# A change to a kernel

A Trainium2 kernel in raw Bass. Each change is traced through the code before it is run; then its result is given, and at the end why.

## The inputs

From the reference program:

~~~python
D_MODEL = 1024
BATCH = 1
SEQ = 512
DEPTH = 1
DEC_BATCH = 8
DEC_SEQ = 4
PAST_LEN = 2048
PAGE_SIZE = 128
HEAD_DIM = 64
HEADS_PER_GROUP = 8
DIL_GROUPS = ((128, 1), (512, 4), (2048, 16))
N_DIL = len(DIL_GROUPS)
N_ATTN_HEADS = N_DIL * HEADS_PER_GROUP
ATTN_WIDTH = N_ATTN_HEADS * HEAD_DIM
ATTN_OUT = HEADS_PER_GROUP * HEAD_DIM
ROT_DIM = HEAD_DIM // 4
ROPE_THETA = 500000.0
QUERY_BLOCK = 128
CONV_WIDTH = D_MODEL
CONV_K = 3
N_EXPERT_GROUPS = 4
EXPERTS_PER_GROUP = 4
TOP_K_IN_GROUP = 2
D_EXPERT = 512
RMS_EPS = 1e-6
IN_COLS = 3 * CONV_WIDTH + 3 * ATTN_WIDTH + 2 * D_MODEL
kernel_name = 'hybrid_conv_dilattn_hmoe_step'
~~~

The reference program's inputs, by name, type and shape:

~~~text
x_prompt: float32 [1, 512, 1024]
x_sample: float32 [8, 4, 1024]
cache_k1: float32 [1, 8, 128, 8, 64]
cache_v1: float32 [1, 8, 128, 8, 64]
cache_k2: float32 [1, 8, 512, 8, 64]
cache_v2: float32 [1, 8, 512, 8, 64]
cache_k3: float32 [1, 8, 2048, 8, 64]
cache_v3: float32 [1, 8, 2048, 8, 64]
state_conv: float32 [1, 8, 2, 1024]
c_prompt: float32 [1, 1024]
c_sample: float32 [8, 1024]
norm1_g: float32 [1, 1024]
norm2_g: float32 [1, 1024]
normf_g: float32 [1024]
w_ada: float32 [1, 1024, 6144]
b_ada: float32 [1, 6144]
w_in: float32 [1, 1024, 9728]
conv_w: float32 [1, 3, 1024]
w_conv_out: float32 [1, 1024, 1024]
w_attn_out: float32 [1, 512, 1024]
w_o: float32 [1, 1024, 1024]
w_rg: float32 [1, 1024, 4]
b_rg: float32 [1, 4]
w_re: float32 [1, 1024, 16]
b_re: float32 [1, 16]
w1: float32 [1, 4, 4, 1024, 512]
w3: float32 [1, 4, 4, 1024, 512]
w2: float32 [1, 4, 4, 512, 1024]
~~~

## The kernel

This version passes the check below. Parts that the changes do not touch are left out, as marked.

~~~python
from contextlib import ExitStack
import concourse.bass as bass
from concourse import mybir
F32 = mybir.dt.float32
F32R = mybir.dt.float32r
BF16 = mybir.dt.bfloat16
U16 = mybir.dt.uint16
I32 = mybir.dt.int32
ALU = mybir.AluOpType
ACT = mybir.ActivationFunctionType
AX = mybir.AxisListType
P = 128
D = 1024
KC = D // P
SEQ = 512
DEC_B, DEC_T = 8, 4
NS = DEC_B * DEC_T
NT = SEQ + NS
HALF = NT // 2
TILES = SEQ // P
# ... lines 21 to 23 left out
AC = HEADS * HD // P
WINDOWS = (128, 512, 2048)
# ... lines 26 to 32 left out
MAX_PAIRS = (MAX_TILES + 1) // 2
XTILES = 2 * MAX_PAIRS + 1
TABLE = 32
COUNT_STEPS = -(-NT // TS) - 1
COL_Q = 3 * D
COL_GC = COL_Q + 3 * GROUPS * AC * P
COL_GA = COL_GC + D
B_P = 9 * AC
A_P = 3 * KC
C_P = 4 * KC
D_P = KC
A0, C0 = B_P, B_P + A_P
D0 = C0 + C_P
N_P = D0 + D_P
RING = 4
LEAD = 3
BLOCK = 512
# ... lines 50 to 55 stand in the diff
UNITS = 2 * TILES
KEYS_P = SEQ + 2 * P
KEYS_S = 2 * SEQ + P + GROUPS * NS
ROT = 8
def _build(nc, x_prompt, x_sample, cache_k1, cache_v1, cache_k2, cache_v2, cache_k3, cache_v3,
           state_conv, c_prompt, c_sample, norm1_g, norm2_g, normf_g, w_ada, b_ada, w_in, conv_w,
           w_conv_out, w_attn_out, w_o, w_rg, b_rg, w_re, b_re, w1, w3, w2,
           k_ident, k_tri, k_sel, k_small, k_ropec, k_ropes, k_maskp, k_masks,
# ... lines 64 to 68 left out
    x_rows = nc.dram_tensor("x_rows", [XTILES * TS, D], F32, kind="Internal").ap()
# ... lines 70 to 72 left out
    class Region:
        def __init__(self, at):
            self.at = at
        def __call__(self, name, shape, dt=F32):
            n = 2 if dt in (BF16, U16) else 4
            for s in shape[1:]:
                n *= s
            t = nc.alloc_sbuf_tensor_at(name, shape, dt, offset=self.at)
            self.at += -(-n // 32) * 32
            assert self.at <= top, (name, self.at, top)
            return t
    keep = Region(base)
    ident = keep("ident", [P, P])
    small = keep("small", [P, 96])
    fold = keep("fold", [P, 32])
    cT = keep("cT", [P, KC, 32])
    stT = keep("stT", [P, KC, 2 * DEC_B])
    modT = keep("modT", [P, 5 * KC, 9])
    mrow = keep("mrow", [P, BLOCK])
    A1 = keep("A1", [P, KC, 9])
    A2 = keep("A2", [P, KC, 9])
    last2 = keep("last2", [P, KC, 2 + 2 * DEC_B])
    stat = keep("stat", [P, 8])
    rstd = keep("rstd", [P, 8])
    oT_at = keep.at
    oT = keep("oT", [P, AC, NT])
    yb_at = keep.at
    adar = Region(yb_at)("adar", [P, RING, 2, BLOCK])
    yb = keep("yb", [P, KC, NT])
    hHi = keep("hHi", [P, KC, NT], F32R)
    hraw = Region(keep.at)("hraw", [P, KC, NT])
    hLo = keep("hLo", [P, KC, NT], F32R)
    wraw = keep("wraw", [P, RING, KC, P])
    whi = keep("whi", [P, RING, KC, P], F32R)
    wlo = keep("wlo", [P, RING, KC, P], F32R)
    c_region = keep.at
# ... lines 109 to 122 stand in the diff
    maskp = r("maskp", [P, TILES, KEYS_P], U16)
    qT = r("qT", [P, 2, GROUPS, NT])
# ... lines 125 to 133 left out
    nb = r("nb", [P, 2])
    rs = r("rs", [P, 2])
    ri = r("ri", [P, 2])
    rope_at = r.at
# ... lines 138 to 140 left out
    r = Region(rope_at)
# ... lines 142 to 146 left out
    r = Region(keep.at)
    kvr = r("kvr", [P, RING, 4 * HEADS * HD])
    kTs_at = r.at
# ... lines 150 to 152 left out
    pTs_at = r.at
    pTs0 = r("pTs0", [P, 9, P])
    pTn0 = r("pTn0", [GROUPS * NS, P])
    masks = r("masks", [P, 2, KEYS_S], U16)
    sst = r("sst", [P, 2, 4])
    sample_end = r.at
    ltok = Region(pTs_at)("ltok", [2 + 2 * DEC_B, D])
    r = Region(kTs_at)
# ... lines 161 to 165 left out
    assert sample_end <= toks_at
    zrow = Region(top - 2048 - 64)("zrow", [P, 512])
    ybHi = Region(toks_at)("ybHi", [P, KC, NT], F32R)
    ybLo = Region(yb_at)("ybLo", [P, KC, NT], F32R)
    r = Region(c_region)
    mixLo = r("mixLo", [P, KC, NT], F32R)
    x2_at = r.at
# ... lines 173 to 178 left out
    r = Region(x2_at)
    x2 = r("x2", [P, TILES + 1, D])
    tokt = r("tokt", [P, 3, D])
    h2_at = r.at
# ... lines 183 to 197 left out
    sqj_at = r.at
    sqj = r("sqj", [P, TILES + 1, P], BF16)
    lgT = Region(sqj_at)("lgT", [20, 2, P])
    r = Region(h2_at)
    h2 = r("h2", [P, TILES + 1, D])
    lg_at = r.at
# ... lines 204 to 216 left out
    assert r.at <= toks_at
    r = Region(oT_at)
    e1 = r("e1", [P, 2, KC, DE])
    e3 = r("e3", [P, 2, KC, DE])
    e2_at = r.at
    e2 = r("e2", [P, 2, FC, D])
    h2T_at = r.at
    xg = r("xg", [TS, 2, D])
    xgT = r("xgT", [P, 2, KC, TS])
    sil = r("sil", [P, 2, FC, TS])
    hid_at = r.at
    hid = r("hid", [P, 2, FC, TS])
    hidLo = Region(hid_at)("hidLo", [P, 2, FC, TS], F32R)
    yev = r("yev", [TS, 2, D])
    assert r.at <= x2_at
    e2Lo = Region(e2_at)("e2Lo", [P, 2, FC, D], F32R)
    r = Region(h2_at)
    e2Hi = r("e2Hi", [P, FC, D], F32R)
    hidHi = r("hidHi", [P, FC, TS], F32R)
    assert r.at <= lg_at
    r = Region(h2T_at)
    h2T = r("h2T", [P, 2, KC, P])
    gate2 = r("gate2", [P, D])
    adar2 = r("adar2", [P, RING, 2, BLOCK])
    assert r.at <= x2_at
    r = Region(oT_at)
    ya = r("ya", [P, TILES + 1, D])
    yb2 = r("yb2", [P, TILES + 1, D])
    junk3 = r("junk3", [P, D])
    psum = nc.alloc_psum_tensor("psum", [P, 8, 512], F32)
# ... lines 247 to 253 left out
    wgc = win[:, :, COL_GC:COL_GC + D]
    wga = win[:, :, COL_GA:COL_GA + D]
    wo = w_o[0].rearrange("(k p) n -> p k n", p=P)
    w1_v = w1[0].rearrange("g e (k p) f -> (g e) p k f", p=P)
    w3_v = w3[0].rearrange("g e (k p) f -> (g e) p k f", p=P)
# ... lines 259 to 264 stand in the diff
        return wada[:, 2 * j:2 * j + 2, BLOCK * nb:BLOCK * nb + BLOCK]
    def piece_source(m):
        if m < A0:
            c, j = divmod(m, 9)
            g, kv = divmod(j, 3)
            col = COL_Q + GROUPS * AC * P * kv + AC * P * g + P * c
            return win[:, :, col:col + P]
        if m < C0:
            f, j = divmod(m - A0, 3)
            return win[:, :, D * j + P * f:D * j + P * f + P]
        assert m >= D0
        return wo[:, :, P * (m - D0):P * (m - D0) + P]
    def branch_source(j, cols):
        if j == 0:
            return wco[:, :, cols], wraw[:, 0]
        if j == 2:
            return wao[:, :, cols], wraw[:, 2, 0:AC]
        return (wgc if j == 1 else wga)[:, :, cols], wraw[:, j]
    kn_rows = nc.dram_tensor("kn_rows", [GROUPS, NS, AC * P], F32, kind="Internal").ap()
    vn_rows = nc.dram_tensor("vn_rows", [GROUPS, NS, AC * P], F32, kind="Internal").ap()
    SHIFTS = []
    for g in (2, 1):
# ... lines 287 to 289 left out
        for b in range(DEC_B):
            for kv in range(1 if g == 2 else 2):
                for i in range(parts):
                    src = caches[g][kv][0, b, DEC_T + i * n:DEC_T + (i + 1) * n].rearrange("r h d -> (r h d)")
                    dst = sample_kv[g][kv][0, b, i * n:(i + 1) * n].rearrange("r h d -> (r h d)")
                    SHIFTS.append((dst.rearrange("(x y) -> x y", x=64), src.rearrange("(x y) -> x y", x=64)))
    for kv in range(2):
        src = caches[0][kv][0, :, DEC_T:].rearrange("b r h d -> b (r h d)")
# ... lines 298 to 304 stand in the diff
    NEW_COL = 9 * P
    def cache_source(w):
        half, kv, j, g = kv_units[w]
# ... lines 308 to 326 left out
    with ExitStack() as ctx:
        def sem(name):
# ... lines 329 to 336 stand in the diff
        raw_in = [sem(f"raw_in{k}") for k in range(RING)]
        silu_done = sem("silu_done")
        first_T = sem("first_T")
        first_ev = sem("first_ev")
        ada_pe = sem("ada_pe")
# ... lines 342 to 348 left out
        xT_pe = sem("xT_pe")
# ... lines 350 to 355 left out
        lo_done = sem("lo_done")
# ... lines 357 to 381 left out
        o_ev = sem("o_ev")
        cu_done = sem("cu_done")
# ... lines 384 to 390 stand in the diff
        ktr_pe = sem("ktr_pe")
        ktr_act = sem("ktr_act")
# ... lines 393 to 414 left out
        late_in = sem("late_in")
# ... lines 416 to 437 left out
        xz_out = sem("xz_out")
# ... lines 439 to 450 left out
        ye_ev0 = sem("ye_ev0")
        ye_ev1 = sem("ye_ev1")
# ... lines 453 to 459 stand in the diff
        y_out = sem("y_out")
        kn_pe = sem("kn_pe")
# ... lines 462 to 474 left out
        def misc_use(G, part):
# ... lines 476 to 478 left out
            if part == 1:
                return G % 2 == 1 and m in ADA_AT
            return G % 2 == 0 and m - 1 in ADA_AT
        MISC = {(G, q): misc_before(G, q) for G in range(2 * C0) for q in range(3) if misc_use(G, q)}
        MISC_ALL = len(MISC)
        @block.sync
        def _(sp):
# ... lines 486 to 489 left out
            sp.dma_start(rows[48:56, :], norm1_g[0].rearrange("(c p) -> c p", p=P)).then_inc(cst_in, 16)
            sp.dma_start(rows[56:64, :], norm2_g[0].rearrange("(c p) -> c p", p=P)).then_inc(cst_in, 16)
# ... lines 492 to 527 stand in the diff
            for m in range(C0, C0 + RING):
                sp.wait_ge(lo_done, m - RING + 1)
                src, dst = branch_source(m - C0, slice(0, P))
                sp.dma_start(dst, src).then_inc(raw_in[m % RING], 16)
            sp.wait_ge(o_ev, UNITS * AC)
# ... lines 533 to 539 stand in the diff
                    done = 12 * h0 + 3 * j0 + (1, 2, 0).index(g0) + 1
                    if kv0 == 0:
# ... lines 542 to 544 left out
                src = cache_source(w)
                dst = kvr[:, w % RING, 0:kv_tiles(g) * 512]
                if g == 2:
                    dst = dst.rearrange("p (r n) -> p r n", n=512)
                sp.dma_start(dst, src).then_inc(kv_in[w % RING], 16)
            def shift_v3(b, j):
                n = (WINDOWS[2] - DEC_T) // 4
                src = cache_v3[0, b, DEC_T + j * n:DEC_T + (j + 1) * n].rearrange("b r h d -> (b r h d)")
                dst = v3_s[0, b, j * n:(j + 1) * n].rearrange("b r h d -> (b r h d)")
                sp.dma_start(dst.rearrange("(x y) -> x y", x=64), src.rearrange("(x y) -> x y", x=64))\
                    .then_inc(shift_out, 16)
            with sp.Fori(0, KC - 1) as f:
                for j in range(RING):
                    shift_v3(bass.ds(f, 1), j)
                    sp.wait_ge(lo_done, 4 * f + (C0 + j + 1))
                    src, dst = branch_source(j, bass.ds(f * P + P, P))
                    sp.dma_start(dst, src).then_inc(raw_in[j], 16)
            for m in range(D0, N_P):
                sp.wait_ge(lo_done, m - RING + 1)
                sp.dma_start(wraw[:, m % RING], piece_source(m)).then_inc(raw_in[m % RING], 16)
                if m == D0 + RING - 1:
                    sp.wait_ge(grp, 2 * D0)
                    sp.wait_ge(g_lo, 2 * KC)
                    for a in range(TILES):
                        for b in range(4):
                            sp.dma_start(x2[32 * b:32 * b + 32, a, :], xp_v[a, b]).then_inc(xr_in, 16)
                    sp.dma_start(x2[0:NS, TILES, :], xs_v).then_inc(xr_in, 16)
            sp.dma_start(tri[:, :], k_tri).then_inc(late_in, 16)
            sp.dma_start(cst[:, :], k_small).then_inc(late_in, 16)
            sp.dma_start(sel[:, :], k_sel).then_inc(late_in, 16)
            sp.dma_start(wr[:, :, 0:4], w_rg[0].rearrange("(k p) n -> p k n", p=P)).then_inc(late_in, 16)
            sp.dma_start(wr[:, :, 4:20], w_re[0].rearrange("(k p) n -> p k n", p=P)).then_inc(late_in, 16)
            sp.dma_start(br[:, 0:4], b_rg.to_broadcast([P, 4])).then_inc(late_in, 16)
            sp.dma_start(br[:, 4:20], b_re.to_broadcast([P, 16])).then_inc(late_in, 16)
# ... lines 579 to 584 left out
            sp.dma_start(gate2[0:NS, :], b_ada[0:1, 5 * D:6 * D].to_broadcast([NS, D])).then_inc(late_in, 16)
            for j in range(RING):
                sp.dma_start(adar2[:, j], ada_source(ADA_LAST[0], j)).then_inc(ada_in[0], 16)
# ... lines 588 to 590 left out
            sp.wait_ge(ada_pe, ADA_LAST[0] + 1)
            for j in range(RING):
                sp.dma_start(adar2[:, j], ada_source(ADA_LAST[1], j)).then_inc(ada_in[0], 16)
            sp.wait_ge(disp_out, 160)
# ... lines 595 to 601 stand in the diff
            sp.dma_start(xg[:, 0, :], x_rows[2 * TS:3 * TS, :]).then_inc(xg_in[0], 16)
            with sp.Fori(1, pairs) as jp:
# ... lines 604 to 622 left out
            sp.wait_ge(shift_out, 16 * (SHIFTS_AB + 4 * KC))
# ... lines 624 to 628 left out
        def _(pe):
# ... lines 630 to 638 left out
            def modulation(bank, ring):
                for kk in range(2):
                    for j in range(RING):
                        mm = pe.matmul(psum[NS * j:NS * j + NS, bank, :], cT[:, 2 * j + kk, :], ring[:, j, kk, :],
                                       start=(kk == 0), stop=(kk == 1))
                mm.then_inc(ada_pe, 1)
            def modulation_T(bank):
                for c in range(RING):
                    mm = pe.matmul(psum[:, bank, 16 * c:16 * c + 9], mrow[:, P * c:P * c + P], fold[:, 0:9],
# ... lines 648 to 664 stand in the diff
                if tt >= 2:
                    pe.wait_ge(xT_ev[0], tt - 1)
                    pe.wait_ge(xT_ev[1], tt - 1)
                for k in range(KC):
# ... lines 669 to 675 stand in the diff
            def project(m, slot, xhi, xlo, t, k_n=KC, free=None, fresh=False):
# ... lines 677 to 686 left out
            def keys_values_T(G):
# ... lines 688 to 691 left out
                if kind(m) == "k":
# ... lines 693 to 695 left out
                    src = kT[:, c % 2, g, :]
                else:
# ... lines 698 to 700 left out
                    src = vf[:, :]
                for a in range(TILES):
                    mm = pe.transpose(psum[:, BANK_KV, P * a:P * a + P], src[:, P * a:P * a + P], ident[:, :])
# ... lines 704 to 706 left out
                at = 0 if kind(m) == "k" else NS * g
                pe.matmul(psum[at:at + NS, BANK_MISC, 0:P], src[:, SEQ:NT], ident[:, :], start=True, stop=True)\
# ... lines 709 to 758 left out
            for G in range(2 * C0):
# ... lines 760 to 762 left out
                attend(G)
# ... lines 764 to 770 stand in the diff
                    modulation_T(BANK_MISC)
                if t == 0:
                    pe.wait_ge(lo_done, m + 1)
# ... lines 774 to 779 left out
            pe.wait_ge(bank_free[0], C0)
            pe.wait_ge(bank_free[1], C0)
# ... lines 782 to 853 left out
            with pe.Fori(0, KC) as f:
                for j in range(RING):
                    pe.wait_ge(lo_done, 4 * f + (C0 + j + 1))
# ... lines 857 to 859 left out
                    for t in range(2):
                        project(None, j, xhi, xlo, t, k_n=AC if j == 2 else KC, free=4 * f + (C0 + j))
# ... lines 862 to 869 left out
            for m in range(D0, N_P):
                pe.wait_ge(lo_done, m + 1)
# ... lines 872 to 876 left out
                if 1 <= f < 5:
# ... lines 878 to 880 left out
                    src, rows_n = (bcp, P) if f % 2 else (bcs, NS)
                    for k in range(KC):
                        mm = pe.transpose(psum[0:rows_n, 5 + k // 4, P * (k % 4):P * (k % 4) + P], src[:, k, :],
# ... lines 884 to 904 left out
            pe.wait_ge(late_in, 128)
# ... lines 906 to 918 left out
            router(TILES)
# ... lines 920 to 926 stand in the diff
            for tt in range(TILES + 1):
# ... lines 928 to 938 left out
            pe.wait_ge(mrow_done, len(ADA_FIRST) + 3)
# ... lines 940 to 958 left out
            with pe.Fori(0, pairs) as jp:
                for q in range(2):
# ... lines 961 to 974 left out
                    for n in range(2):
                        cols = slice(512 * n, 512 * n + 512)
                        pe.wait_ge(hi_done, 4 * jp + (N_P + 2 * q + n + 1))
                        pe.wait_ge(lo_done, 4 * jp + (N_P + 2 * q + n + 1))
# ... lines 979 to 984 left out
                                               start=(part == 0 and fc == 0), stop=(part == 2 and fc == FC - 1))
# ... lines 986 to 999 stand in the diff
                    act.wait_ge(sq_done, tt)
                act.activation(junk[0:n, :], xt[0:n, tt, :], ACT.Square,
                               accum_out=stat[0:n, tt:tt + 1]).then_inc(sq_done, 1)
# ... lines 1003 to 1011 stand in the diff
                    act.wait_ge(grp, pe_groups)
# ... lines 1013 to 1025 stand in the diff
                act.wait_ge(xT_ev[1], TILES + 1)
                for k in range(4 * half, 4 * half + 4):
                    act.activation(hHi[:, k, 0:SEQ], xT[:, k, 0:SEQ], ACT.Identity,
                                   bias=modT[:, k, 0:1], scale=A1[:, k, 0:1]).then_inc(hhi_done, 1)
                act.wait_ge(hsam_done, half + 1)
# ... lines 1031 to 1038 stand in the diff
                    if m + LEAD < C0:
                        split_hi_at(m + LEAD)
                    if 2 <= m < B_P + 2 and kind(m - 2) == "v":
# ... lines 1042 to 1047 left out
                        act.activation(Vt[:, c % 2, :, g, :], psum[:, BANK_KV, :].rearrange("p (a n) -> p a n", n=P),
                                       ACT.Copy).then_inc(vt_ev, 1)
                    step = step_of(G)
                    u = unit_at(step - 1)
                    if u:
# ... lines 1053 to 1055 left out
                        act.activation(pTa[:, :], psum[:, BANK_PT, 0:3 * P], ACT.Copy).then_inc(pta_ev, 1)
                    u = unit_at(step)
                    if u:
                        s = u[0] % 2
                        act.wait_ge(s_nb, u[0] + 1)
                        act.activation(pr[:, s], pr[:, s], ACT.Exp, bias=nb[:, s:s + 1], scale=SCALE,
                                       accum_out=rs[:, s:s + 1]).then_inc(s_exp, 1)
                if kind(m) == "b":
# ... lines 1064 to 1067 left out
                    act.activation(gb[:, t, :], psum[:, t, 0:HALF], ACT.Copy).then_inc(bank_free[t], 1)
                if kind(m) in "qkvu":
                    act.wait_ge(grp, G + 1)
                    if kind(m) in "qk":
# ... lines 1072 to 1074 left out
                        dst = rb[:, t, :]
                    elif kind(m) == "v":
                        if m >= 3:
                            act.wait_ge(kn_pe, 2 * (m // 3))
                        dst = vf[:, HALF * t:HALF * t + HALF]
                    else:
                        if m == A0:
                            act.wait_ge(rope_done, 4 * GROUPS * AC)
                        act.wait_ge(bank_free[t], m)
# ... lines 1084 to 1090 stand in the diff
                split_hi_at(m)
            act.wait_ge(yb_done, 2 * KC)
            for half in range(2):
                for n in range(0, 12 * AC, 2):
# ... lines 1095 to 1099 left out
                    act.activation(kTs[:, x % RING, 0:P * kv_tiles(g)], psum[:, 0, 0:P * kv_tiles(g)],
                                   ACT.Copy).then_inc(ktr_act, 1)
                    if half == 0 and n % 4 == 0 and n // 4 < KC:
                        act.activation(ybHi[:, n // 4, :], yb[:, n // 4, :], ACT.Copy).then_inc(yo_hi, 1)
# ... lines 1104 to 1108 left out
            act.activation(oHi[:, :, :], oT[:, :, :], ACT.Copy).then_inc(yo_hi, 1)
            with act.Fori(0, KC) as f:
                for j in range(RING):
                    split_hi(None, (j + LEAD) % RING, 16 * f + 16 * ((C0 + j + LEAD) // RING + 1), 8 * f + 2 * (C0 + j))
                    for t in range(2):
                        act.wait_ge(grp, 8 * f + (2 * (C0 + j) + t + 1))
# ... lines 1115 to 1118 left out
                        act.activation((gsg if j % 2 else gyc)[:, t, :], psum[:, t, 0:HALF],
                                       ACT.Sigmoid if j % 2 else ACT.Copy).then_inc(bank_free[t], 1)
            split_hi_at(D0 + LEAD)
            for f in range(KC):
                if D0 + LEAD + 1 + f < N_P:
                    split_hi_at(D0 + LEAD + 1 + f)
# ... lines 1125 to 1134 left out
            for tt in range(TILES + 1):
# ... lines 1136 to 1139 left out
                src = psum[:, 2 * (tt % 2):2 * (tt % 2) + 2, :].rearrange("p b (k n) -> p (b k) n", n=P)
                act.activation(h2T[:, tt % 2, :, 0:n], src[:, :, 0:n], ACT.Copy).then_inc(h2T_ev, 1)
# ... lines 1142 to 1150 left out
            with act.Fori(0, pairs) as jp:
                for q in range(2):
# ... lines 1153 to 1158 left out
                    for n in range(2):
                        cols = slice(512 * n, 512 * n + 512)
                        act.activation(e2Hi[:, :, cols], e2[:, q, :, cols], ACT.Copy).then_inc(hi_done, 1)
                    act.wait_ge(ye_pe, 4 * jp + (2 * q + 5))
                    act.wait_ge(ye_out[q], 16 * jp + 16)
                    act.activation(yev[:, q, 0:512], psum[0:TS, 6, :], ACT.Copy).then_inc(ye_ev0, 1)
# ... lines 1165 to 1167 left out
            def first_choice(tt):
                n = P if tt < TILES else NS
                act.wait_ge(yg_in[tt], 32)
                act.activation(ya[0:n, tt], ya[0:n, tt], ACT.Copy, scale=cw[0:n, 0, tt:tt + 1]).then_inc(ya_done, 1)
            first_choice(0)
            for tt in range(TILES + 2):
# ... lines 1174 to 1183 left out
                if tt:
# ... lines 1185 to 1187 left out
                    act.activation(x2[0:n, a, :], x2[0:n, a, :], ACT.Copy, scale=rstd[0:n, a:a + 1]).then_inc(xn_done, 1)
        @block.vector
        def _(dve):
# ... lines 1191 to 1207 left out
            def split_lo(slot, count):
                dve.wait_ge(hi_done, count)
                dve.tensor_tensor(wlo[:, slot], wraw[:, slot], whi[:, slot].bitcast(F32), ALU.subtract)\
                   .then_inc(lo_done, 1)
            def modulation_rows(i, bank):
                dve.wait_ge(ada_pe, i + 1)
# ... lines 1214 to 1216 left out
            def modulation_columns(i, blk, bank):
                dve.wait_ge(mT_pe, i + 1)
                return dve.tensor_tensor(modT[:, 4 * blk:4 * blk + 4, :],
                                         psum[:, bank, 0:64].rearrange("p (k n) -> p k n", n=16)[:, :, 0:9],
                                         small[:, 4 * blk:4 * blk + 4].unsqueeze(2).to_broadcast([P, 4, 9]), ALU.add)
            def first_modulation(i):
                modulation_rows(i, 4 + i % 2)
                modulation_columns(i, ADA_FIRST[i], 6 + i % 2).then_inc(ada_ev, 1)
            def modulate(half):
                ks = slice(4 * half, 4 * half + 4)
                dve.wait_ge(ada_ev, 2 * half + 2)
                own(dve.tensor_scalar(A1[:, ks, :], modT[:, KC + 4 * half:KC + 4 * half + 4, :], 1.0, None, ALU.add))
                dve.tensor_tensor(A1[:, ks, :], A1[:, ks, :],
                                  small[:, 48 + 4 * half:52 + 4 * half].unsqueeze(2).to_broadcast([P, 4, 9]),
                                  ALU.mult).then_inc(a1_done, 1)
                dve.wait_ge(a1_done, half + 1)
                dve.wait_ge(xT_ev[0], TILES + 1)
                dve.wait_ge(xT_ev[1], TILES + 1)
                src = xT[:, ks, SEQ:NT].rearrange("p k (b q) -> p k b q", q=DEC_T)
                dst = hraw[:, ks, SEQ:NT].rearrange("p k (b q) -> p k b q", q=DEC_T)
                shape = [P, 4, DEC_B, DEC_T]
                own(dve.tensor_tensor(dst, src, A1[:, ks, 1:9].unsqueeze(3).to_broadcast(shape), ALU.mult))
                dve.tensor_tensor(dst, dst, modT[:, ks, 1:9].unsqueeze(3).to_broadcast(shape), ALU.add)\
                   .then_inc(hsam_done, 1)
# ... lines 1241 to 1271 stand in the diff
                g, kv = divmod(j, 3)
                R = 4 * (m // 3) + 2 * kv + t
# ... lines 1274 to 1280 left out
            def conv(f, part):
                w = [small[:, 64 + KC * j + f:65 + KC * j + f] for j in range(3)]
                def tap(dst, src, j):
                    own(dve.scalar_tensor_tensor(dst, src, w[j], dst, ALU.mult, ALU.add))
# ... lines 1285 to 1311 left out
            for G in range(2 * C0):
# ... lines 1313 to 1332 left out
                if t == 0 and m + LEAD < C0:
                    split_lo((m + LEAD) % RING, m + LEAD + 1)
                if t == 0:
# ... lines 1336 to 1341 left out
                    u = unit_at(step)
                    if u:
# ... lines 1344 to 1350 stand in the diff
                            dve.wait_ge(s_exp, n - 1)
                        dve.tensor_tensor_reduce(out=pr[:, s], in0=score[:, 0:KEYS_P], in1=maskp[:, a].bitcast(BF16),
# ... lines 1353 to 1355 left out
                        dve.tensor_scalar(nb[:, s:s + 1], nmx[:, s:s + 1], -SCALE, None, ALU.mult).then_inc(s_nb, 1)
                else:
# ... lines 1358 to 1369 left out
                    if misc_use(G, 1):
                        blk = ADA_AT[m]
                        dve.wait_ge(ada_pe, blk + 1)
                        dve.wait_ge(mT_pe, blk)
                        dve.tensor_copy(mrow[:, :], psum[:, BANK_MISC, :]).then_inc(misc_ev, 1)
                if misc_use(G, 2):
                    blk = ADA_AT[m - 1]
# ... lines 1377 to 1402 left out
            for m in range(C0, C0 + LEAD):
# ... lines 1404 to 1408 left out
            for half in range(2):
                for n in range(1, 12 * AC, 2):
# ... lines 1411 to 1417 left out
                    if half == 0 and n % 4 == 3 and n // 4 < KC:
                        dve.wait_ge(yo_hi, n // 4 + 1)
                        dve.tensor_tensor(ybLo[:, n // 4, :], yb[:, n // 4, :], ybHi[:, n // 4, :].bitcast(F32),
# ... lines 1421 to 1427 stand in the diff
                                         op1=ALU.max, accum_out=sst[:, half, 0:1]).then_inc(ss_mx, 1)
                dve.wait_ge(ss_mx, half + 1)
                dve.tensor_scalar(sst[:, half, 1:2], sst[:, half, 0:1], -SCALE, None, ALU.mult).then_inc(ss_nb, 1)
            dve.wait_ge(conv_out, 32)
            for half in range(2):
# ... lines 1433 to 1446 left out
                for hh in range(2):
                    part = slice(HD * hh, HD * hh + HD)
                    src = psum[part, 4, 0:P].rearrange("p (k j n) -> p k j n", k=AC, j=4)[:, :, :, 4 * hh:4 * hh + 4]
                    dst = oT[part, :, SEQ + 16 * half:SEQ + 16 * half + 16].rearrange("p k (j q) -> p k j q", q=DEC_T)
                    dve.tensor_copy(dst, src).then_inc(so_ev, 1)
# ... lines 1452 to 1455 left out
            with dve.Fori(0, KC) as f:
                for j in range(RING):
                    split_lo((j + LEAD) % RING, 4 * f + (C0 + j + LEAD + 1))
                    for t in range(2):
                        if j == 1:
                            dve.wait_ge(bank_free[t], 4 * f + (C0 + 2))
                            dve.tensor_tensor(gm1[:, t, :], gsg[:, t, :], gyc[:, t, :], ALU.mult).then_inc(g_m1, 1)
                        if j == 3:
                            cols = slice(HALF * t, HALF * t + HALF)
                            dve.wait_ge(bank_free[t], 4 * f + (C0 + 4))
# ... lines 1466 to 1475 left out
            own(dve.tensor_tensor(A2[:, :, :], A2[:, :, :], small[:, 56:64].unsqueeze(2).to_broadcast([P, KC, 9]),
# ... lines 1477 to 1488 left out
            for m in range(D0, N_P):
                if m + LEAD < N_P:
# ... lines 1491 to 1510 left out
                if f < 4:
# ... lines 1512 to 1514 left out
                    if f % 2 == 0:
                        dve.tensor_copy(bcp[:, :, :], prm[:, :, 0:1].to_broadcast([P, KC, P])).then_inc(bc_done, 1)
# ... lines 1517 to 1530 left out
            dve.wait_ge(late_in, 128)
# ... lines 1532 to 1534 left out
            dve.tensor_scalar(stat[:, :], stat[:, :], 1.0 / D, EPS, ALU.mult, ALU.add).then_inc(ms_done, 1)
# ... lines 1536 to 1602 left out
            own(dve.tensor_tensor(cmpt[:, :, :], ends[0:1, 4].unsqueeze(1).to_broadcast(shape),
                                  cst[0:1, 32:32 + TABLE].unsqueeze(2).to_broadcast(shape), ALU.is_le))
# ... lines 1605 to 1609 left out
            own(dve.tensor_tensor(eidf[:, 32:32 + more], ends[0:1, 4, NE - 1:NE].to_broadcast([1, more]),
# ... lines 1611 to 1615 left out
            dve.wait_ge(ada_pe, 12)
            dve.wait_ge(late_in, 128)
# ... lines 1618 to 1640 left out
            dve.tensor_copy(tokt[:, 2, :], psum[:, 6:8, :].rearrange("p b n -> p (b n)")).then_inc(bcT_ev, 1)
# ... lines 1642 to 1645 left out
            with dve.Fori(0, pairs) as jp:
                for q in range(2):
                    for n in range(2):
                        cols = slice(512 * n, 512 * n + 512)
                        dve.wait_ge(hi_done, 4 * jp + (N_P + 2 * q + n + 1))
                        dve.tensor_tensor(e2Lo[:, q, :, cols], e2[:, q, :, cols], e2Hi[:, :, cols].bitcast(F32),
                                          ALU.subtract).then_inc(lo_done, 1)
# ... lines 1653 to 1664 left out
                    dve.wait_ge(xgT_pe, 2 * jp + (q + 3))
                    rows_T_copy(1 - q)
# ... lines 1667 to 1673 stand in the diff
                if tt <= TILES:
                    n = P if tt < TILES else NS
                    tab_ = tokt if tt < TILES else toks
# ... lines 1677 to 1680 left out
                if tt:
                    dve.wait_ge(f_sq, a + 1)
                    dve.tensor_scalar(stat[0:m, a:a + 1], stat[0:m, a:a + 1], 1.0 / D, EPS, ALU.mult, ALU.add)\
# ... lines 1684 to 1690 left out
                    dve.tensor_tensor(x2[0:n, tt, :], x2[0:n, tt, :], ya[0:n, tt], ALU.add).then_inc(f_mix, 1)
# ... lines 1692 to 1697 stand in the diff
                         for kv in range(2)] for g in range(GROUPS)]
            def store(g, kv, c, src, done):
                lo = 24 if g == 0 else 0
                for b in range(4):
                    pool.dma_start(prompt_v[g][kv][b][:, :, P * c:P * c + P], src[32 * b + lo:32 * b + 32])\
                        .then_inc(done, 16)
            rotated = 0
            for G in range(2 * B_P + 8):
                m, t = divmod(G, 2)
                if m < B_P and kind(m) in "qk":
# ... lines 1708 to 1714 stand in the diff
                    pool.tensor_tensor(t1[:, t, :], rb[:, t, :], ropec[:, cols], ALU.mult).then_inc(rot_done, 1)
                    pool.wait_ge(shuf_done, R + 1)
                    pool.tensor_tensor(shb[:, t, :], shb[:, t, :], ropes[:, cols], ALU.mult)\
# ... lines 1718 to 1750 left out
            for g in range(GROUPS):
                for kv, src in enumerate((kn_rows, vn_rows)):
                    dst = sample_kv[g][kv][0, :, WINDOWS[g] - DEC_T:].rearrange("b q h d -> b (q h d)")
                    pool.dma_start(dst, src[g].rearrange("(b q) n -> b (q n)", q=DEC_T)).then_inc(tail_out, 16)
            pool.wait_ge(lt_ev, 2)
# ... lines 1756 to 1762 stand in the diff
                for tt in range(TILES + 1):
# ... lines 1764 to 1771 left out
            for tt in range(TILES + 1):
                n = P if tt < TILES else NS
                for r_, dst in enumerate((ya, yb2)):
# ... lines 1775 to 1781 stand in the diff
                pool.tensor_tensor(x2[0:n, tt, :], x2[0:n, tt, :], tokt[0:n, 0, :], ALU.mult).then_inc(f_y, 1)
_INS = ['x_prompt', 'x_sample', 'cache_k1', 'cache_v1', 'cache_k2', 'cache_v2', 'cache_k3', 'cache_v3', 'state_conv',
        'c_prompt', 'c_sample', 'norm1_g', 'norm2_g', 'normf_g', 'w_ada', 'b_ada', 'w_in', 'conv_w', 'w_conv_out',
# ... lines 1785 to 1787 left out
_OUTS = [(1, SEQ, D), (DEC_B, DEC_T, D)] \
    + [_kv(1, min(w, SEQ)) for w in WINDOWS for _ in range(2)] + [(1, 1, 2, D)] \
    + [_kv(DEC_B, w) for w in WINDOWS for _ in range(2)] + [(1, DEC_B, 2, D)]
def _constants():
# ... lines 1792 to 1797 left out
    ropec = np.ones((P, NT), np.float32)
    ropes = np.zeros((P, NT), np.float32)
    for h in range(2):
        for i in range(ROT):
            for s, sign in ((0, -1.0), (ROT, 1.0)):
                ropec[HD * h + s + i] = np.cos(ang[:, i])
                ropes[HD * h + s + i] = sign * np.sin(ang[:, i])
    off = np.float32(-1.0e30)
    maskp = np.full((P, TILES, KEYS_P), off, np.float32)
    for a in range(TILES):
        tq = time[P * a:P * a + P][:, None]
        back = tq - time[None, :]
        maskp[:, a, 0:SEQ][(back >= 0) & (back <= WINDOWS[0])] = 0
        back = tq - time[P * a:P * a + P][None, :]
        for g, dil in ((1, 4), (2, 16)):
            view = maskp[:, a, SEQ + P * (g - 1):SEQ + P * g]
            view[(back >= 0) & (back % dil == 0) & (back <= WINDOWS[g])] = 0
    masks = np.full((P, 2, KEYS_S), off, np.float32)
    part = np.arange(P)
    j, q = part // NS, part % DEC_T
    row = np.arange(P)
    for half in range(2):
        m = masks[:, half]
# ... lines 1821 to 1841 left out
    return {
        "k_ident": np.eye(P, dtype=np.float32), "k_tri": np.triu(np.ones((P, P), np.float32), 1), "k_sel": sel,
        "k_small": small, "k_ropec": ropec, "k_ropes": ropes, "k_maskp": bf(maskp), "k_masks": bf(masks),
# ... lines 1845 to 1861 left out
~~~

## The check

Each version is built for the chip and then run in the instruction-level simulator with its race detector on. The run must end, and the outputs must be finite and agree with the reference within bounds. A version can fail by a data race, a semaphore race, a deadlock, NaN or inf, wrong values, a read of memory that it has not written, or a refusal by the build. The simulator fills memory that was never written with NaN and refuses most reads of bytes that still belong to an earlier tile.

## Change 1, to the kernel above

~~~diff
--- before.py
+++ after.py
@@ -50,6 +50,7 @@
 ADA_FIRST = (0, 2, 1, 3)
 ADA_MID = (4, 5, 6, 7, 8, 9)
 ADA_LAST = (10, 11)
+ADA_LEAD = 2
 ADA_AT = {5 * i + 3: nb for i, nb in enumerate(ADA_MID)}
 SLOTS_B = 2 * 9
 STEPS = 9
@@ -109,14 +110,19 @@
     QB = keep("QB", [P, GROUPS, AC, DEC_B, NS])
     kTn = keep("kTn", [P, GROUPS, AC, NS])
     Vn = keep("Vn", [GROUPS * NS, AC, P])
-    r = Region(keep.at)
-    xt = r("xt", [P, TILES + 1, D])
+    r = Region(oT_at)
     junk = r("junk", [P, D])
     ctok = r("ctok", [9, D])
+    assert r.at <= yb_at
+    r = Region(c_region)
+    adarD = r("adarD", [P, RING, 2, BLOCK])
+    xt = r("xt", [P, TILES + 1, D])
     sttok = r("sttok", [2 * DEC_B, D])
     rows = r("rows", [88, P])
     adarB = r("adarB", [P, RING, 2, BLOCK])
     xT = r("xT", [P, KC, NT])
+    adarC = r("adarC", [P, RING, 2, BLOCK])
+    first_rings = (adar, adarB, adarC, adarD)
     r = Region(keep.at)
     ropec = r("ropec", [P, NT])
     ropes = r("ropes", [P, NT])
@@ -259,6 +265,7 @@
     w2_v = w2[0].rearrange("g e (k p) f -> (g e) p k f", p=P)
     xp_v = x_prompt[0].rearrange("(n b a) d -> a b n d", b=4, a=TILES)
     yp_v = y_prompt[0].rearrange("(n b a) d -> a b n d", b=4, a=TILES)
+    xall_v = x_prompt[0].rearrange("(n b a) d -> b n a d", b=4, a=TILES)
     xs_v = x_sample.rearrange("b q d -> (b q) d")
     ys_v = y_sample.rearrange("b q d -> (b q) d")
     def ada_source(nb, j):
@@ -298,7 +305,8 @@
         dst = sample_kv[0][kv][0, :, 0:WINDOWS[0] - DEC_T].rearrange("b r h d -> b (r h d)")
         SHIFTS.append((dst.rearrange("b (x y) -> b x y", x=4), src.rearrange("b (x y) -> b x y", x=4)))
     SHIFTS_AB = len(SHIFTS)
-    assert SHIFTS_AB <= C0
+    ZERO_N = C0 - RING - SHIFTS_AB
+    assert ZERO_N >= 1
     kv_units = [(half, kv, j, g) for kv in range(2) for half in range(2) for j in range(4) for g in (1, 2, 0)]
     K_COL = {1: 0, 2: 4 * P, 0: 8 * P}
     K_TILE = {1: 0, 2: 4, 0: 8}
@@ -329,8 +337,8 @@
             return ctx.enter_context(nc.semaphore(name))
         cst_in = sem("cst_in")
         x_in = sem("x_in")
-        rope_in = sem("rope_in")
-        ada_in = [sem("ada_in0"), sem("ada_in1")]
+        table_in = sem("table_in")
+        ada_in = [sem(f"ada_in{k}") for k in range(4)]
         a1_done = sem("a1_done")
         xT_ev = [sem("xT_ev0"), sem("xT_ev1")]
         hsam_done = sem("hsam_done")
@@ -384,7 +392,6 @@
         yb_done = sem("yb_done")
         shift_out = sem("shift_out")
         conv_out = sem("conv_out")
-        mask_in = sem("mask_in")
         kv_in = [sem(f"kv_in{k}") for k in range(RING)]
         osm_done = sem("osm_done")
         orow_pe = sem("orow_pe")
@@ -453,7 +460,6 @@
         ye_out = [sem("ye_out0"), sem("ye_out1")]
         ya_done = sem("ya_done")
         yg_in = [sem(f"yg_in{k}") for k in range(TILES + 1)]
-        nf_in = sem("nf_in")
         f_mix = sem("f_mix")
         f_sq = sem("f_sq")
         f_y = sem("f_y")
@@ -492,36 +498,34 @@
             sp.dma_start(rows[64:88, :], conv_w[0].rearrange("j (c p) -> (j c) p", p=P)).then_inc(cst_in, 16)
             sp.dma_start(sttok[:, :], state_conv[0].rearrange("b r d -> (b r) d")).then_inc(cst_in, 16)
             for i, nb in enumerate(ADA_FIRST):
-                if i == 2:
-                    for m in range(RING):
-                        sp.dma_start(wraw[:, m], piece_source(m)).then_inc(raw_in[m], 16)
-                if i >= 2:
-                    sp.wait_ge(ada_pe, i - 1)
+                if i == 3:
+                    sp.dma_start(wraw[:, 0], piece_source(0)).then_inc(raw_in[0], 16)
                 for j in range(RING):
-                    sp.dma_start((adar, adarB)[i % 2][:, j], ada_source(nb, j))\
-                        .then_inc(ada_in[i % 2], 16)
-            for m in range(C0):
+                    sp.dma_start(first_rings[i][:, j], ada_source(nb, j)).then_inc(ada_in[i], 16)
+            for m in range(1, RING):
+                sp.dma_start(wraw[:, m], piece_source(m)).then_inc(raw_in[m], 16)
+            for m in range(RING, C0):
+                sp.wait_ge(lo_done, m - RING + 1)
+                sp.dma_start(wraw[:, m % RING], piece_source(m)).then_inc(raw_in[m % RING], 16)
                 if m == RING:
                     sp.wait_ge(hlo_done, KC)
                     sp.wait_ge(first_ev, 3)
-                    sp.dma_start(ropec[:, :], k_ropec).then_inc(rope_in, 16)
-                    sp.dma_start(ropes[:, :], k_ropes).then_inc(rope_in, 16)
-                    sp.dma_start(maskp[:, :, :], k_maskp).then_inc(rope_in, 16)
-                if m >= RING:
-                    sp.wait_ge(lo_done, m - RING + 1)
-                    sp.dma_start(wraw[:, m % RING], piece_source(m)).then_inc(raw_in[m % RING], 16)
-                if m + 2 in ADA_AT:
-                    nb = ADA_AT[m + 2]
-                    sp.wait_ge(ada_pe, nb)
-                    for j in range(RING):
+                    sp.dma_start(ropec[:, :], k_ropec).then_inc(table_in, 16)
+                    sp.dma_start(ropes[:, :], k_ropes).then_inc(table_in, 16)
+                    sp.dma_start(maskp[:, :, :], k_maskp).then_inc(table_in, 16)
+                for j in range(RING):
+                    if m - ADA_LEAD - j in ADA_AT:
+                        nb = ADA_AT[m - ADA_LEAD - j]
+                        if j == 0:
+                            sp.wait_ge(ada_pe, nb)
                         sp.dma_start(adar[:, j], ada_source(nb, j)).then_inc(ada_in[0], 16)
-                if m < SHIFTS_AB:
-                    dst, src = SHIFTS[m]
+                if m < SHIFTS_AB + RING:
+                    dst, src = SHIFTS[m - RING]
                     sp.dma_start(dst, src).then_inc(shift_out, 16)
                 else:
-                    if m == SHIFTS_AB:
+                    if m == SHIFTS_AB + RING:
                         sp.wait_ge(zrow_done, 1)
-                    n0, n1 = (XTILES * (m - SHIFTS_AB + n) // (C0 - SHIFTS_AB) for n in range(2))
+                    n0, n1 = (XTILES * (m - SHIFTS_AB - RING + n) // ZERO_N for n in range(2))
                     zdst = x_rows[TS * n0:TS * n1].rearrange("(p r) (o n) -> p (r o) n", p=TS, n=512)
                     zsrc = zrow[0:TS, :].rearrange("p (o n) -> p o n", o=1)
                     sp.dma_start(zdst, zsrc.to_broadcast([TS, 2 * (n1 - n0), 512])).then_inc(xz_out, 16)
@@ -533,7 +537,7 @@
             for k in range(2):
                 sp.wait_ge(k_out[k], 64 * (GROUPS * AC // 2))
                 sp.wait_ge(v_out[k], 64 * GROUPS * (AC // 2))
-            sp.dma_start(masks[:, :, :], k_masks).then_inc(mask_in, 16)
+            sp.dma_start(masks[:, :, :], k_masks).then_inc(table_in, 64)
             for w, (half, kv, j, g) in enumerate(kv_units):
                 if w >= RING:
                     h0, kv0, j0, g0 = kv_units[w - RING]
@@ -595,7 +599,7 @@
             sp.dma_start(xg[:, 0, :], x_rows[0:TS, :]).then_inc(xg_in[0], 16)
             sp.dma_start(xg[:, 1, :], x_rows[TS:2 * TS, :]).then_inc(xg_in[1], 16)
             sp.wait_ge(h2_done, TILES + 1)
-            sp.dma_start(tokt[:, 0, :], normf_g.rearrange("(a n) -> a n", a=1).to_broadcast([P, D])).then_inc(nf_in, 16)
+            sp.dma_start(tokt[:, 0, :], normf_g.rearrange("(a n) -> a n", a=1).to_broadcast([P, D])).then_inc(late_in, 16)
             sp.wait_ge(tab_done, 1)
             pairs = sp.value_load(tab[0:1, TABLE:TABLE + 1], min_val=NE // 2, max_val=MAX_PAIRS)
             sp.wait_ge(xgT_pe, 2)
@@ -648,17 +652,16 @@
                                    start=True, stop=True)
                 mm.then_inc(mT_pe, 1)
             def first_modulation(i):
-                pe.wait_ge(ada_in[i % 2], 64 * (i // 2 + 1))
+                pe.wait_ge(ada_in[i], 64)
                 if i >= 2:
                     pe.wait_ge(mrow_done, i - 1)
-                modulation(4 + i % 2, (adar, adarB)[i % 2])
+                modulation(4 + i % 2, first_rings[i])
                 pe.wait_ge(mrow_done, i + 1)
                 if i >= 2:
                     pe.wait_ge(ada_ev, i - 1)
                 modulation_T(6 + i % 2)
             pe.wait_ge(first_ev, 3)
-            for i in range(2):
-                first_modulation(i)
+            first_modulation(0)
             for tt in range(TILES + 1):
                 n = P if tt < TILES else NS
                 pe.wait_ge(xn_done, tt + 1)
@@ -669,7 +672,7 @@
                     mm = pe.transpose(psum[:, 2 * (tt % 2) + k // 4, P * (k % 4):P * (k % 4) + n],
                                       xt[0:n, tt, P * k:P * k + P], ident[0:n, 0:n])
                 mm.then_inc(xT_pe, 1)
-            for i in range(2, 4):
+            for i in range(1, 4):
                 first_modulation(i)
             pe.wait_ge(xT_ev[0], TILES + 1)
             pe.wait_ge(xT_ev[1], TILES + 1)
@@ -764,7 +767,7 @@
                 if misc_use(G, 1):
                     if MISC[G, 1] > 0:
                         pe.wait_ge(misc_ev, MISC[G, 1])
-                    pe.wait_ge(ada_in[0], 64 * (ADA_AT[m] - 1))
+                    pe.wait_ge(ada_in[0], 64 * (ADA_AT[m] - 2))
                     modulation(BANK_MISC, adar)
                 if misc_use(G, 2):
                     pe.wait_ge(misc_ev, MISC[G, 2])
@@ -920,7 +923,7 @@
             router_T(TILES - 1)
             router_T(TILES)
             def last_gate_rows(nb):
-                pe.wait_ge(ada_in[0], 64 * (nb - 1))
+                pe.wait_ge(ada_in[0], 64 * (nb - 2))
                 modulation(2 + nb - ADA_LAST[0], adar2)
             last_gate_rows(ADA_LAST[0])
             pe.wait_ge(oh_done, 1)
@@ -986,14 +989,13 @@
                         mm.then_inc(ye_pe, 1)
         @block.scalar
         def _(act):
-            for a in range(TILES):
-                for b in range(4):
-                    act.dma_start(xt[32 * b:32 * b + 32, a, :], xp_v[a, b]).then_inc(x_in, 16)
+            for b in range(4):
+                act.dma_start(xt[32 * b:32 * b + 32, 0:TILES, :], xall_v[b]).then_inc(x_in, 16)
             act.dma_start(xt[0:NS, TILES, :], xs_v).then_inc(x_in, 16)
             act.wait_ge(cst_in, 128)
             act.activation(ctok[:, :], ctok[:, :], ACT.Silu).then_inc(silu_done, 1)
             act.wait_ge(first_ev, 1)
-            act.wait_ge(x_in, 16 * (4 * TILES + 1))
+            act.wait_ge(x_in, 16 * 5)
             for tt in range(TILES + 1):
                 n = P if tt < TILES else NS
                 if tt:
@@ -1003,9 +1005,18 @@
             act.wait_ge(ms_done, 1)
             act.activation(rstd[:, :], stat[:, :], ACT.Sqrt).then_inc(sqrt_done, 1)
             act.wait_ge(rec_done, 1)
+            def x_columns(tt):
+                n = P if tt < TILES else NS
+                act.wait_ge(xT_pe, tt + 1)
+                act.activation(xT[:, 4:8, P * tt:P * tt + n],
+                               psum[:, 2 * (tt % 2) + 1, :].rearrange("p (k n) -> p k n", n=P)[:, :, 0:n],
+                               ACT.Copy).then_inc(xT_ev[1], 1)
             for tt in range(TILES + 1):
                 n = P if tt < TILES else NS
                 act.activation(xt[0:n, tt, :], xt[0:n, tt, :], ACT.Copy, scale=rstd[0:n, tt:tt + 1]).then_inc(xn_done, 1)
+                if tt >= 1:
+                    x_columns(tt - 1)
+            x_columns(TILES)
             def split_hi(m, slot, count, pe_groups):
                 act.wait_ge(raw_in[slot], count)
                 if pe_groups is not None:
@@ -1013,13 +1024,6 @@
                 act.activation(whi[:, slot], wraw[:, slot], ACT.Copy).then_inc(hi_done, 1)
             def split_hi_at(m):
                 split_hi(m, m % RING, 16 * (m // RING + 1), 2 * (m - RING + 1) if m >= RING else None)
-            for tt in range(TILES + 1):
-                n = P if tt < TILES else NS
-                act.wait_ge(xT_pe, tt + 1)
-                act.activation(xT[:, 4:8, P * tt:P * tt + n],
-                               psum[:, 2 * (tt % 2) + 1, :].rearrange("p (k n) -> p k n", n=P)[:, :, 0:n],
-                               ACT.Copy).then_inc(xT_ev[1], 1)
-            split_hi_at(0)
             for half in range(2):
                 act.wait_ge(a1_done, half + 1)
                 act.wait_ge(xT_ev[0], TILES + 1)
@@ -1031,8 +1035,9 @@
                 act.activation(hHi[:, 4 * half:4 * half + 4, SEQ:NT], hraw[:, 4 * half:4 * half + 4, SEQ:NT],
                                ACT.Copy).then_inc(hhi_done, 1)
                 if half == 0:
-                    for m in range(1, LEAD):
-                        split_hi_at(m)
+                    split_hi_at(0)
+            for m in range(1, LEAD):
+                split_hi_at(m)
             for G in range(2 * C0):
                 m, t = divmod(G, 2)
                 if t == 0:
@@ -1084,7 +1089,7 @@
                         dst = u_sb[:, t, :]
                     act.activation(dst, psum[:, t, 0:HALF], ACT.Copy).then_inc(bank_free[t], 1)
             act.wait_ge(lt_pe, 1)
-            act.wait_ge(mask_in, 16)
+            act.wait_ge(table_in, 64)
             for n in range(2):
                 act.activation(ltok[:, 512 * n:512 * n + 512], psum[0:18, 6 + n, :], ACT.Copy).then_inc(lt_ev, 1)
             for m in range(C0, C0 + LEAD):
@@ -1241,31 +1246,34 @@
                 for k in range(4 * half, 4 * half + 4):
                     dve.tensor_scalar(hraw[:, k, 0:SEQ], xT[:, k, 0:SEQ], A1[:, k, 0:1], modT[:, k, 0:1],
                                       ALU.mult, ALU.add).then_inc(hraw_done, 1)
+            def modulated_lo(half):
                 dve.wait_ge(hsam_done, half + 1)
                 dve.wait_ge(hhi_done, 5 * half + 5)
                 for k in range(4 * half, 4 * half + 4):
                     dve.wait_ge(hraw_done, k + 1)
                     dve.tensor_tensor(hLo[:, k, :], hraw[:, k, :], hHi[:, k, :].bitcast(F32), ALU.subtract)\
                        .then_inc(hlo_done, 1)
-            for i in range(2):
-                first_modulation(i)
             dve.wait_ge(sq_done, TILES + 1)
             dve.tensor_scalar(stat[:, :], stat[:, :], 1.0 / D, EPS, ALU.mult, ALU.add).then_inc(ms_done, 1)
             dve.wait_ge(sqrt_done, 1)
             dve.reciprocal(rstd[:, :], rstd[:, :]).then_inc(rec_done, 1)
+            first_modulation(0)
             for tt in range(TILES + 1):
                 n = P if tt < TILES else NS
                 dve.wait_ge(xT_pe, tt + 1)
                 dve.tensor_copy(xT[:, 0:4, P * tt:P * tt + n],
                                 psum[:, 2 * (tt % 2), :].rearrange("p (k n) -> p k n", n=P)[:, :, 0:n])\
                    .then_inc(xT_ev[0], 1)
+            first_modulation(1)
+            modulate(0)
+            first_modulation(2)
+            modulated_lo(0)
             split_lo(0, 1)
-            modulate(0)
-            for i in range(2, 4):
-                first_modulation(i)
+            first_modulation(3)
+            modulate(1)
+            modulated_lo(1)
             for m in range(1, LEAD):
                 split_lo(m, m + 1)
-            modulate(1)
             def rope_add(G):
                 m, t = divmod(G, 2)
                 c, j = divmod(m, 9)
@@ -1344,7 +1352,7 @@
                         n, c, a, h = u
                         s = n % 2
                         if n == 0:
-                            dve.wait_ge(rope_in, 48)
+                            dve.wait_ge(table_in, 48)
                         dve.wait_ge(s_pe, n + 1)
                         if n >= 2:
                             dve.wait_ge(ptb_pe, n - 1)
@@ -1421,7 +1429,7 @@
                                           ALU.subtract).then_inc(yo_lo, 1)
                     if half == 1 and n == 9:
                         normalise(0)
-                dve.wait_ge(mask_in, 16)
+                dve.wait_ge(table_in, 64)
                 dve.wait_ge(ssn_pe, half + 1)
                 dve.tensor_tensor_reduce(out=ps_[:, half], in0=score_s[half][:, 0:KEYS_S],
                                          in1=masks[:, half].bitcast(BF16), scale=1.0, scalar=NEG, op0=ALU.add,
@@ -1667,7 +1675,7 @@
                     dve.wait_ge(ye_pe, 4 * jp + (2 * q + 6))
                     dve.wait_ge(ye_out[q], 16 * jp + 16)
                     dve.tensor_copy(yev[:, q, 512:1024], psum[0:TS, 7, :]).then_inc(ye_ev1, 1)
-            dve.wait_ge(nf_in, 16)
+            dve.wait_ge(late_in, 144)
             for tt in range(TILES + 2):
                 a = tt - 1
                 m = P if a < TILES else NS
@@ -1692,6 +1700,7 @@
         @block.gpsimd
         def _(pool):
             pool.memset(zrow[:, :], 0.0).then_inc(zrow_done, 1)
+            pool.wait_ge(ada_pe, len(ADA_FIRST))
             pool.memset(QB[:, :, :, :, :], 0.0).then_inc(qb_zero, 1)
             pool.wait_ge(qb_zero, 1)
             prompt_v = [[prompt_kv[g][kv][0, 0].rearrange("(n b a) h d -> b n a (h d)", b=4, a=TILES)
@@ -1708,7 +1717,7 @@
                     R = 4 * (m // 3) + 2 * (m % 3) + t
                     cols = slice(HALF * t, HALF * t + HALF)
                     if R == 0:
-                        pool.wait_ge(rope_in, 48)
+                        pool.wait_ge(table_in, 48)
                     pool.wait_ge(bank_free[t], m + 1)
                     if R >= 2:
                         pool.wait_ge(rope_done, R - 1)
@@ -1756,7 +1765,7 @@
             pool.dma_start(conv_p[0, 0], ltok[0:2, :]).then_inc(conv_out, 16)
             pool.dma_start(conv_s[0].rearrange("b r c -> (b r) c"), ltok[2:18, :]).then_inc(conv_out, 16)
             pool.wait_ge(conv_out, 32)
-            pool.wait_ge(xz_out, 16 * (C0 - SHIFTS_AB))
+            pool.wait_ge(xz_out, 16 * ZERO_N)
             pool.wait_ge(slot_done, 1)
             pool.wait_ge(h2_done, TILES + 1)
             for r_ in range(2):
@@ -1775,7 +1784,7 @@
                     pool.indirect_dma_start(dst[0:n, tt], None, y_rows,
                                             bass.IndirectOffsetOnAxis(sloti[0:n, r_, tt:tt + 1], 0))\
                         .then_inc(yg_in[tt], 16)
-            pool.wait_ge(nf_in, 16)
+            pool.wait_ge(late_in, 144)
             for tt in range(TILES + 1):
                 n = P if tt < TILES else NS
                 pool.wait_ge(xn_done, TILES + 2 + tt)
~~~

### Trace

1. Hunks in order.
- ADA_LEAD = 2 is added.
- junk and ctok move to oT_at. adarD, xt, sttok, rows, adarB, xT and adarC are laid from c_region, forming four first rings.
- xall_v is added.
- ZERO_N replaces C0 - SHIFTS_AB.
- table_in replaces rope_in and mask_in, ada_in grows to four, and nf_in goes into late_in.
- SP loads all four first rings without waits. Pieces 1 to 3 follow, and the loop runs from RING. Mid rings arrive one slot per trip. Shifts and zero stores are re-indexed.
- The masks DMA increments table_in by 64.
- PE, ACT and DVE prologues are reordered, and PE counts become 64 * (nb - 2).
- x loads become four DMAs plus one.
- Pool waits ada_pe 4 before the QB memset.

2. Space. Bytes per partition from base: ident through rstd 7264, oT 8704, yb, hHi and hLo 17408 each, wraw, whi and wlo 16384 each. This puts c_region at 117344. The new region adds 16384 + 20480 + 4096 + 512 + 16384 + 17408 + 16384 = 91648, ending at base + 208992. The Trainium skill's SBUF page gives about 208 KiB usable, 212992 bytes. With base near 0, zrow would start at 210880, above the end. The definitions of base and top are left out, so the room of less than 2 KiB depends on them.

3. Does adarD collide with QB, kTn or Vn? These take 12288 + 1536 + 2048 = 15872 bytes, all under adarD (16384). Its last 512 bytes lie under ropec. The QB memset waits `pool.wait_ge(ada_pe, len(ADA_FIRST))`, and the fourth increment rides on the last matmul that reads adarD. ropec is loaded after `sp.wait_ge(hlo_done, KC)`. The eighth hlo_done follows modulate(1), which waits ada_ev 4, after ada_pe 4. Both reuses are ordered. The same hlo_done chain covers xt, xT, adarB and adarC. oT is written by attention, long after junk and ctok are finished.

4. x load. xall_v[b] is [32, 4, 1024], matching xt[32b:32b+32, 0:4, :], with index (n, b, a) as in xp_v. Five DMAs give 80, and the wait is 16 * 5.

5. Prologue deadlock? PE runs fm(0), transposes 0 to 4, then fm(1), fm(2), fm(3). DVE does the stat work, fm(0), five xT copies, fm(1), modulate(0), fm(2), lo(0), split 0, fm(3), modulate(1), lo(1).
- ACT scales tt = 0 and tt = 1, then x_columns(0) waits xT_pe 1. PE needs only xn_done 1 for that.
- PE at tt = 2 waits xT_ev 1 from both engines, and ACT has passed x_columns(0) by then or can. At tt = 4 it waits 3, and x_columns(2) follows scaling 3. The last call, x_columns(4), waits xT_pe 5.
- PE fm(2) needs mrow_done 3, given by DVE after modulate(0), which needs ada_ev 2 and xT_ev 5. No cycle.
- modulated_lo(0) waits hhi_done 5. ACT gives four plus one in half 0, needing a1_done 1 and hsam_done 1, both from modulate(0).
- split_lo(0, 1) waits hi_done 1. ACT runs split_hi_at(0) at the end of half 0, and raw_in[0] was issued without a wait.
- Half 1 brings hhi_done to 10, then splits 1 and 2 on both engines.

6. Data in the prologue. ADA_FIRST[0:2] = (0, 2) gives modT blocks 0 and 2, shift and scale of half 0, before modulate(0). fm(2) and fm(3) give blocks 1 and 3 before modulate(1). hraw and hLo share bytes, but each half touches its own k slices, and modulated_lo waits for ACT's hhi_done. The wait before writing mrow is in lines left out; each DVE first_modulation still waits its own mT_pe before the next.

7. Mid rings. ADA_AT is {3:4, 8:5, 13:6, 18:7, 23:8, 28:9}. Key 3 loads slots at SP m = 5, 6, 7, 8, while PE uses it at m = 3. Can SP reach m = 8? It waits lo_done 5, piece 4, which DVE splits in its trip m = 1. ACT's split there needs grp 2. PE at m = 3 is not needed.
- Key 8: SP m = 10 waits ada_pe 5, and m = 13 waits lo_done 10, split at trip m = 6 < 8.
- Key 28: SP m = 33 waits lo_done 30, split at trip 26.
- Counts: 64 from the first ring, then 128 for nb 4, 448 for nb 9, 512 and 576 for nb 10 and 11. `64 * (nb - 2)` agrees. Slots 1 to 3 are rewritten after slot 0's wait on ada_pe.

8. Shifts and zeros. The loop has 56 trips: SHIFTS_AB shifts, then ZERO_N stores, with fractions running 0 to XTILES. Pool waits 16 * ZERO_N. The assert is left to SHIFTS_AB, whose parts are in lines left out.

9. late_in. The printed loads are tri, cst, sel, two wr, two br and gate2: eight, 128. normf makes 144, which both new waits name. It is issued after h2_done 5. DVE's first late_in 128 wait appears before that norm's statistics, so normf seems unable to help the 128 waits along; the h2 lines themselves are left out.

10. table_in. Three tables give 48, and Pool at R == 0 and DVE at n == 0 wait 48. Masks come after o_ev, k_out and v_out, so they cannot feed those waits. Masks then add 64, taking the count to 112, while readers wait 64. A 16 would have matched exactly. Can 64 be met before masks land? If the increment arrives as one completion event, the value jumps 48 to 112 with the data there. The Trainium skill's DMA page allows larger multiples of 16 and says the HWDGE sequencer adds the excess. If those 48 came at issue, the count would be 96, and by this wait alone DVE could read masks early, a data race. The page does not give the moment of the excess, so this stays open on the chip. The DVE read is `in1=masks[:, half].bitcast(BF16)`. A builder that insists on exactly 16 would refuse it, but the documented larger multiples speak against that.

11. Weighing. Reordering, ring counts and aliases close on printed lines. The riskiest new access is the masks read behind `table_in, 64`, whose producer increments by 64. It holds when the increment is posted at completion and fails when it is split. The space margin is second. The forecast leans narrowly to a pass, with a data race on masks as the main alternative.

Verdict before the run: it passes the check (chance of passing: 59 in 100).

### Result

The version failed with a semaphore race.

~~~text
SemaphoreRace: Activation (I-7743) waits for semaphore $102 table_in >= 64, which can be met part-way through SP (I-423) (incremented it to 112): on hardware the wait may pass before all of it has landed.
~~~

## Trying a fix

Step 10 weighs this split. The message settles it: SP's masks DMA takes table_in from 48 to 112, so Activation's wait for 64 can pass part-way. The tables already give 48; a masks increment of 16 makes 64 the full count, for DVE's wait too.

~~~diff
--- before.py
+++ after.py
@@ -538,5 +538,5 @@
                 sp.wait_ge(k_out[k], 64 * (GROUPS * AC // 2))
                 sp.wait_ge(v_out[k], 64 * GROUPS * (AC // 2))
-            sp.dma_start(masks[:, :, :], k_masks).then_inc(table_in, 64)
+            sp.dma_start(masks[:, :, :], k_masks).then_inc(table_in, 16)
             for w, (half, kv, j, g) in enumerate(kv_units):
                 if w >= RING:
~~~

Three tables and the masks now total 64, exactly what both late readers wait for. The masks DMA is issued after k_out and v_out, hence behind the Pool wait for 48, so it cannot stand in for a table. The late_in total of 144 and the ring counts also match. What remains is a fault that the first hid: the less than 2 KiB below zrow, or an ordering that rests on left-out lines. A pass is clearly the likelier outcome. Chance of passing: 85 in 100.

The patched version passed the check.

The run confirms that an increment of 16 on the masks load cures the fault and that the layout, the ring counts and `late_in, 144` pass with it; the patched version was not run on a chip. The patch adds no wait and gives up no part of the change: the masks stay on `table_in`. Raising both waits for 64 to 112, the total after the full increment of 64, would meet the rule as well; that was not run.

## Why change 1 failed

The rule comes from the message: a wait must not be satisfiable part-way through one DMA's increment. Before the change the masks had a semaphore of their own, `mask_in`, raised by 16 in one DMA and waited for at 16, so both waits needed its full count.

On a chip, this wait may pass early, but harm from it is not shown (not run). The Trainium skill's page "DMA: Bandwidth & Descriptors" says each engine posts +1 and, on HWDGE, the sequencer adds any excess over 16. It says the sequencer writes the 16 − k share immediately, and puts a `sem_increment` above k and that share in the same extra-write branch. With an excess of 48 written early, the count would be 96 before data lands, so `table_in` alone would not keep DVE from reading stale masks. That page does not state the moment of the excess outright.

The trace in hindsight. Step 10 reached the place and the arithmetic but left the point open. It supposed that the increment might arrive "as one completion event", which the DMA page contradicts: completion is a series of +1 writes plus the sequencer's share. Whichever order those take, the awaited value is an intermediate one, and that page says that only the full count means all data landed. The doubt about timing on the chip did not bear on a check for semaphore races, where a wait that can be met part-way is enough. Step 10 also named a data race as the alternative, where the fault is met first at the wait.

Step 11 repeats the supposition when it says that the access "holds when the increment is posted at completion": even then the wait for 64 names a value inside the increment from 48 to 112. It then ranked the open point below a pass. Its second concern, the space margin, was no fault: the build gave a program, and the patched version passes with the same layout. The mid ring counts of step 7 and the 144 of step 9 hold.

To carry over. When DMA semaphores are merged or an increment is changed, add up the total after each DMA. A wait for a DMA's data must name at least the total after its full increment, and never a value inside any DMA's increment. An increment that the wait does not count must be ordered after the wait or after the increments that it counts.
